# A change to a kernel

A Trainium2 kernel in Tile. Each change is traced through the code before it is run; then its result is given, and at the end why.

## The inputs

From the reference program:

~~~python
D_MODEL = 1024
BATCH = 1
SEQ = 256
DEPTH = 2
EPS = 1e-6
GLA_HEADS = 4
GLA_DK = 128
GLA_DV = 256
GLA_GATE_RANK = 16
GLA_GATE_TAU = 16.0
GLA_CHUNK = 64
GLA_PROJ = GLA_HEADS * (2 * GLA_DK + 2 * GLA_DV) + GLA_GATE_RANK
SWA_HEADS = 16
SWA_KV_HEADS = 4
SWA_GROUP = SWA_HEADS // SWA_KV_HEADS
SWA_HEAD_DIM = 64
SWA_WINDOW = 128
SWA_BLOCK = 128
ROT_DIM = SWA_HEAD_DIM // 4
ROPE_THETA = 500000.0
PEER_HEADS = 8
PEER_N_KEYS = 128
PEER_EXPERTS = PEER_N_KEYS * PEER_N_KEYS
PEER_TOPK = 16
PEER_QDIM = 256
PEER_BLOCK = 128
DEPTH_2 = 1
RET_HEADS = 4
RET_DK = 256
RET_DV = 256
RET_CHUNK = 128
MLA_HEADS = 8
MLA_NOPE = 128
MLA_ROPE = 64
MLA_V = 128
MLA_Q_LORA = 384
MLA_KV_LORA = 256
ATTN_BLOCK = 128
ROPE_THETA_2 = 10000.0
N_GROUPS = 4
EXPERTS_PER_GROUP = 8
TOP_K = 2
D_EXPERT = 256
RET_QK_W = RET_HEADS * RET_DK
RET_V_W = RET_HEADS * RET_DV
MLA_V_W = MLA_HEADS * MLA_V
IN_W = sum(SPLITS)
_drawn_inputs = setup_inputs
def setup_inputs(seed=0):
    out = dict(first_inputs(seed))
    for name, value in second_inputs(seed + 1).items():
        if name != "x":
            out[name + "_2"] = value
    return out
def setup_inputs(seed=0):
    import zlib
    import numpy as np
    out = dict(_drawn_inputs(seed))
    spreads = {}
    factors = {'norm_g': 3.077,
     'gla_b_g2': 3.75,
     'gla_norm_g': 5.56,
     'kv_mod_b': 4.792,
     'kv_norm_g': 8.0,
     'swa_sinks': 6.986,
     'norm1_2': 7.397,
     'norm2_2': 4.484,
     'q_norm_2': 8.0,
     'kv_norm_2': 8.0,
     'b_grp_2': 8.0,
     'b_exp_2': 6.089,
     'final_norm_2': 2.844}
    for name, (base, spread) in spreads.items():
        noise = np.random.default_rng([zlib.crc32(name.encode()), seed]).standard_normal(out[name].shape)
        drawn = base * np.exp(spread * noise) if base else spread * noise
        out[name] = __import__('jax').numpy.asarray(drawn.astype(out[name].dtype))
    for name, factor in factors.items():
        out[name] = (out[name] * factor).astype(out[name].dtype)
    return out
~~~

## The kernel

This version passes the check below. Parts that the changes do not touch are left out, as marked.

~~~python
import itertools
import math
from contextlib import ExitStack
import numpy as np
import concourse.bass as bass
import concourse.tile as tile
from concourse import mybir
from concourse._compat import with_exitstack
F32 = mybir.dt.float32
F32R = mybir.dt.float32r
I32 = mybir.dt.int32
U32 = mybir.dt.uint32
AFTER = mybir.DependencyInfo(mybir.DependencyClass.Sync, mybir.DependencyReason.DATA)
AF = mybir.ActivationFunctionType
OP = mybir.AluOpType
# ... lines 16 to 22 left out
STAIR_OFF = [sum(STAIR[:i]) for i in range(16)]
NCAND = sum(STAIR)
# ... lines 25 to 129 left out
class Prog:
    def __init__(self, ctx, tc, A, pages):
        self.ctx, self.tc, self.A, self.nc = ctx, tc, A, tc.nc
        nc = self.nc
        self.cp = ctx.enter_context(tc.tile_pool(name="cp", bufs=1))
# ... lines 135 to 148 left out
        self.ss, self.ss1 = [[None, None] for _ in range(2)], [[None, None] for _ in range(2)]
# ... lines 150 to 157 left out
        self.X = self.x8()
# ... lines 159 to 173 left out
    def temps(self, pool, bufs=4, width=1024):
# ... lines 175 to 179 left out
    def x8(self, dt=F32):
        return self.cp.tile([128, 2, D], dt, name="X", tag="X", bufs=1)
# ... lines 182 to 187 left out
    def fill(self, ahead):
        nc = self.nc
        while self.split_at < min(self.taken + ahead + 1, len(self.pages)):
            for src in self.pages[self.split_at + len(self.landed):self.split_at + 1 + self.early]:
                r = self.raw()[:, :src.shape[-1]]
                nc.sync.dma_start(r, src)
                self.landed.append(r)
            self.split_at += 1
            r = self.landed.pop(0)
# ... lines 197 to 205 left out
            self.ready.append((hi[:, :n], lo[:, :n]))
    def page(self, ahead=2):
        self.fill(ahead)
        self.taken += 1
        return self.ready.pop(0)
# ... lines 211 to 215 left out
    def proj_nat(self, act, K, N, outs, done=None):
        nn = (N + 511) // 512
        w = N // nn
        for o in outs:
            o.extend(self.bank("acc") for _ in range(nn))
        held = []
        for k in range(K):
            held.append(self.page(2 if done is None or k < K - 1 else 1))
            if done is not None and k == K - 2:
                continue
            for tb in range(2):
                t = slice(tb * 128, tb * 128 + 128)
                for n in range(nn):
                    c = slice(n * w, n * w + w)
# ... lines 230 to 232 left out
                    if done is not None and k == K - 1:
# ... lines 234 to 236 left out
    def proj_T(self, act, K, nchunk, outs, done=None, col=None):
        outs.extend(self.bank("acc") for _ in range((nchunk + 1) // 2))
        col = col or (lambda i: slice(i * 128, i * 128 + 128))
        held = []
        for k in range(K):
            held.append(self.page(2 if k < K - 1 else 1))
            if k == K - 2:
                continue
            for i in range(nchunk):
# ... lines 246 to 251 left out
                if k == K - 1 and done is not None and i % 2:
# ... lines 253 to 267 left out
    def work(self, n):
        for _ in range(n):
# ... lines 270 to 272 left out
    def drive(self, main, side=None):
        for _ in main:
            if side is not None:
# ... lines 276 to 301 left out
    def sums(self, tb, n, ss=None, src=None):
        if ss is None:
            ss = self.cp.tile([128, 1], F32, name="ss", tag="ss", bufs=12)
        self.ss[tb][n] = ss
        src = self.X[:, tb, n * 512:n * 512 + 512] if src is None else src
        self.nc.scalar.activation(self.tmp()[:, :512], src, AF.Square, accum_out=ss)
    def rows(self, tb, eng=None):
        e = eng or self.nc.vector
        for n in range(2):
            if self.ss[tb][n] is None:
# ... lines 312 to 335 left out
    def turned(self, tags=("tp", "tp", "tp", "gv")):
        nc = self.nc
        banks = [self.bank(t) for t in tags]
        for tb in range(2):
            if self.dg[tb] is None:
# ... lines 341 to 348 left out
    def affine(self, i, banks, a, sh, hi, lo, nch=8):
        nc = self.nc
        t = self.tmp()
        at = lambda x, j, k: x[:, (2 * j + k) * 256:(2 * j + k) * 256 + 256]
        def aff(j, k):
            c, o, b = 2 * (i + j) + k, at(t, j, k), banks[j][:, k * 256:k * 256 + 256]
            if j and sh is None:
# ... lines 356 to 358 left out
            elif sh is None:
# ... lines 360 to 373 left out
    def modulate(self, name, hi, lo, gain=None, banks=None):
        if gain is not None:
# ... lines 376 to 384 left out
    def gemv(self, cidx, w, h, ns, done):
        nc = self.nc
        acc = self.acc
        ps = self.bank("gv") if acc is None else None
# ... lines 389 to 393 left out
        for c in range(8):
# ... lines 395 to 397 left out
            if acc is None:
# ... lines 399 to 404 left out
        if acc is not None:
# ... lines 406 to 410 left out
        if acc is None:
            yield
            yield
    def mods(self, *names):
        nc, A = self.nc, self.A
        for nm in names:
# ... lines 417 to 422 left out
            ns = 2 if ng is None else 4
            m = None if ng is None else self.cp.tile([128, 2, 8], F32, name="mc_" + nm)
            for h in {"c": (0,), "d": (1,)}.get(nm[0], (0, 1)):
                def done(ps):
# ... lines 427 to 431 left out
                    if ng is None:
# ... lines 433 to 439 left out
                    cs = slice(4 * h, 4 * h + 4)
# ... lines 441 to 469 left out
    def residual(self, G, banks, tb, n, ss=None, turn=True):
        nc = self.nc
        c = slice(n * 512, n * 512 + 512)
# ... lines 473 to 477 left out
        if self.gnext is not None:
# ... lines 479 to 482 left out
        if turn and tb:
            self.diag(n, self.gnext is not None)
    def gla(self):
        nc, A, tc = self.nc, self.A, self.tc
        with tc.tile_pool(name="gp", bufs=1) as gp:
# ... lines 488 to 491 left out
            for _ in range(5):
# ... lines 493 to 499 left out
            for _ in range(4):
# ... lines 501 to 504 left out
            def start():
# ... lines 506 to 510 left out
                for _ in a0:
# ... lines 512 to 522 left out
            def gates():
# ... lines 524 to 566 left out
            def aside():
                yield from start()
                yield from gates()
# ... lines 570 to 586 left out
            def scores():
# ... lines 588 to 599 left out
                for h in range(4):
                    nc.tensor.transpose(pk[:, h * 128:h * 128 + 128], kk[:, h], self.ident)
                nc.scalar.copy(kn.rearrange("p a b -> p (a b)"), pk)
                yield
                for tb in range(2):
                    t = slice(tb * 128, tb * 128 + 128)
                    p1, p2 = self.bank("tp"), self.bank("tp")
                    for h in range(4):
                        nc.tensor.matmul(p1[:, h * 128:h * 128 + 128], lhsT=kt[:, h, t], rhs=qt[:, h, t],
                                         start=True, stop=True)
                        nc.tensor.matmul(p2[:64, h * 128:h * 128 + 128], lhsT=kd[:, h, tb * 128:tb * 128 + 64],
                                         rhs=qt[:, h, t], start=True, stop=True)
                    p1v = p1.rearrange("p (h c) -> p h c", h=4)
                    p2v = p2.rearrange("p (h c) -> p h c", h=4)
                    nc.vector.copy_predicated(sT[:, tb], tri[:, None, :].bitcast(I32).to_broadcast([128, 4, 128]), p1v)
                    nc.vector.tensor_copy(sT[:64, tb, :, 64:], p2v[:64, :, 64:])
                    yield
            def mixing():
                for i in range(2):
                    p = self.bank("tp")
                    for h in range(2):
                        nc.tensor.matmul(p[:, h * 256:h * 256 + 256], lhsT=kn[:, 2 * i + h], rhs=v[:, 0, 2 * i + h],
                                         start=True, stop=True)
                    nc.scalar.copy(st[:, 2 * i:2 * i + 2].rearrange("p a b -> p (a b)"), p)
                    yield
                for tb in range(2):
                    ps = []
                    for i in range(2):
                        p = self.bank("tp")
                        ps.append(p)
                        for hh in range(2):
                            h = 2 * i + hh
                            q = p[:, hh * 256:hh * 256 + 256]
                            nc.tensor.matmul(q, lhsT=sT[:, tb, h], rhs=v[:, tb, h], start=True, stop=tb == 0)
                            if tb:
                                nc.tensor.matmul(q, lhsT=qq[:, h], rhs=st[:, h], start=False, stop=True)
                            nc.scalar.activation(self.tmp()[:, :256], q, AF.Square,
                                                 accum_out=gss[:, tb * 4 + h:tb * 4 + h + 1])
                    r = self.rstd(gss[:, tb * 4:tb * 4 + 4], 256, 4)
                    for h in range(4):
                        nc.vector.tensor_scalar(o[:, tb, h], ps[h // 2][:, (h % 2) * 256:(h % 2) * 256 + 256],
                                                r[:, h:h + 1], None, op0=OP.mult)
                    yield
                    yield
            pv = [[], []]
            self.drive(self.proj_nat(act, 8, 1024, pv, lambda tb, n: nc.scalar.copy(
                v[:, tb, 2 * n:2 * n + 2].rearrange("p a b -> p (a b)"), pv[tb][n])), side)
            pv = [[], []]
            def gate(tb, n):
                if tb == n == 0:
                    for _ in side:
                        pass
                t = self.tmp()[:, :512]
                nc.scalar.activation(t, pv[tb][n], AF.Silu)
                d = o[:, tb, 2 * n:2 * n + 2].rearrange("p a b -> p (a b)")
                nc.vector.tensor_tensor(d, d, t, OP.mult)
            self.drive(self.proj_nat(act, 8, 1024, pv, gate), side)
            oh, ol = big("oh", F32R), big("ol", F32R)
            banks = []
            self.transpose_to(lambda tb: o[:, tb].rearrange("p a b -> p (a b)"),
                              lambda c0, n, b: banks.append(b.rearrange("p k t -> p (k t)")), tag="tp4")
            for i in (0, 2):
                self.affine(i, banks[i:i + 2], lambda c: self.glan[:, c % 2:c % 2 + 1], None, oh, ol)
            self.need("c0")
            G = self.gbcast("c0", gp.tile([128, 1024], F32, name="G"))
            y = [[], []]
            self.drive(self.proj_nat((oh, ol), 8, 1024, y, lambda tb, n: self.residual(G, y, tb, n)))
            for _ in self.zq:
                pass
            self.need("b0")
            self.acc, self.graw, self.bg, self.rate = None, self.raw, self.later, 0
    def peer(self, l, mcname, rate=0.0, due=(), fuse=False):
        nc, A, tc = self.nc, self.A, self.tc
        with tc.tile_pool(name=f"ap{l}", bufs=1) as ap:
            W = ap.tile([128, 128, 256], F32, name="A")
            flat = W.rearrange("p a b -> p (a b)")
            turn_ = [0]
            def tmp():
                i = turn_[0] = (turn_[0] + 1) % 8
                return flat[:, (16 + 4 * i) * 256:(20 + 4 * i) * 256]
# ... lines 680 to 687 stand in the diff
            xd = self.dp.tile([128, 2, D], F32, name="xd")
            nc.sync.dma_start(xd, self.X)
            self.rate, self.due = 0, due
            qT = W[:, 74:90, :]
            subk = W[:, 73].rearrange("p (s n) -> p s n", s=2)
            nc.sync.dma_start(subk, A["subk"][:, l])
            S0 = flat[:, 90 * 256:106 * 256].rearrange("p (b h s n) -> p b h s n", b=2, h=8, s=2)
            for g in range(2):
                bk = []
                self.drive(self.proj_T((xh, xl), 8, 8, bk, lambda i: nc.scalar.copy(
                    qT[:, g * 8 + 2 * i:g * 8 + 2 * i + 2], bk[i].rearrange("p (a b) -> p a b", a=2))), rest)
            def topk():
                for tb in range(2):
                    for hp in range(4):
                        b = self.bank("tp")
                        for j in range(4):
                            nc.tensor.matmul(b[:, j * 128:j * 128 + 128],
                                             lhsT=qT[:, hp * 4 + j, tb * 128:tb * 128 + 128],
                                             rhs=subk[:, j % 2], start=True, stop=True)
                        nc.scalar.copy(S0[:, tb, 2 * hp:2 * hp + 2].rearrange("p h s n -> p (h s n)"), b)
                        yield 0.1
                base = 106 * 256
                pos = [base]
                def take(*shape, dt=F32):
                    n = int(np.prod(shape))
                    v = flat[:, pos[0]:pos[0] + n]
                    pos[0] += n
                    if dt != F32:
                        v = v.bitcast(dt)
                    if len(shape) == 2:
                        v = v.rearrange("p (a b) -> p a b", a=shape[0])
                    elif len(shape) == 3:
                        v = v.rearrange("p (a b c) -> p a b c", a=shape[0], b=shape[1])
                    return v
                V, I, If = take(2, 8, 16), take(2, 8, 16, dt=U32), take(2, 8, 16)
                cand, E = take(8, NCAND), take(8, NCAND)
                CV, CI, CIf = take(8, 16), take(8, 16, dt=U32), take(8, 16)
                oh, Ev = take(3, 16, NCAND), take(8, 16)
                i1, i2, g = take(8, 16), take(8, 16), take(8, 16)
                sm, s2 = take(8), take(2, 128)
                nc.vector.tensor_tensor(s2[:, 0], self.ident, self.iota, OP.mult)
                nc.vector.tensor_reduce(tok, s2[:, 0], axis=AX.X, op=OP.add)
                def top16(src, tmp, v, i):
                    nc.vector.max(v[:, 0:8], src)
                    nc.vector.max_index(i[:, 0:8], v[:, 0:8], src)
                    nc.vector.match_replace(tmp, v[:, 0:8], src, -3.0e38)
                    nc.vector.max(v[:, 8:16], tmp)
                    nc.vector.max_index(i[:, 8:16], v[:, 8:16], tmp)
                def best(h):
                    for k in (h, h + 1):
                        top16(cand[:, k], s2[:, 0, :NCAND], CV[:, k], CI[:, k])
                        yield 1.3
                    nc.vector.tensor_copy(CIf[:, h:h + 2], CI[:, h:h + 2])
                    yield 0.9
                def numbers(h):
                    for k in (h, h + 1):
                        x = oh[:, k % 3]
                        nc.vector.tensor_tensor(x, self.iota[:, None, :NCAND].to_broadcast([128, 16, NCAND]),
                                                CIf[:, k, :, None].to_broadcast([128, 16, NCAND]), OP.is_equal)
                        yield 1.0
                        nc.vector.tensor_tensor(x, x, E[:, k:k + 1, :].to_broadcast([128, 16, NCAND]), OP.mult)
                        yield 1.0
                def total(h):
                    for k in (h, h + 1):
                        nc.vector.tensor_reduce(Ev[:, k], oh[:, k % 3], axis=AX.X, op=OP.add)
                        yield 1.0
                for tb in range(2):
                    for h in range(8):
                        for s in range(2):
                            top16(S0[:, tb, h, s], s2[:, s], V[:, s, h], I[:, s, h])
                            yield 1.7
                    nc.vector.tensor_copy(If, I)
                    nc.vector.tensor_scalar(If[:, 0], If[:, 0], 128.0, None, op0=OP.mult)
                    yield 1.5
                    for i in range(9):
                        n, o = STAIR[i], STAIR_OFF[i]
                        if i < 8:
                            sl = slice(o, o + n)
                            for dst, src in ((cand, V), (E, If)):
                                nc.vector.tensor_tensor(dst[:, :, sl], src[:, 1, :, 0:n],
                                                        src[:, 0, :, i:i + 1].to_broadcast([128, 8, n]), OP.add)
                        else:
                            for dst, src in ((cand, V), (E, If)):
                                nc.vector.tensor_tensor(dst[:, :, o:o + 8], src[:, 0, :, 8:16],
                                                        src[:, 1, :, 0:1].to_broadcast([128, 8, 8]), OP.add)
                        yield 0.4
                    w = g if tb else gate
                    for h in range(0, 8, 2):
                        yield from best(h)
                        yield from numbers(h)
                        yield from total(h)
                        p = slice(h, h + 2)
                        nc.vector.tensor_tensor(w[:, p], CV[:, p], CV[:, p, 0:1].to_broadcast([128, 2, 16]),
                                                OP.subtract)
                        nc.scalar.activation(w[:, p], w[:, p], AF.Exp)
                        if tb:
                            continue
                        nc.vector.scalar_tensor_tensor(row[:, p], Ev[:, p], 128.0,
                                                       tok[:, 0:1, None].to_broadcast([128, 2, 16]),
                                                       op0=OP.mult, op1=OP.add)
                        yield 0.2
                        nc.vector.tensor_reduce(sm[:, p], w[:, p], axis=AX.X, op=OP.add)
                        nc.vector.reciprocal(sm[:, p], sm[:, p])
                        nc.vector.tensor_tensor(w[:, p], w[:, p], sm[:, p, None].to_broadcast([128, 2, 16]), OP.mult)
                        todo.extend((k, j) for k in (h, h + 1) for j in range(16))
                        yield 0.3
                    if tb == 0:
                        continue
                    nc.vector.tensor_scalar(i1, Ev, 1.0 / 128, -127.0 / 256, op0=OP.mult, op1=OP.add)
                    nc.vector.tensor_scalar(i1, i1, 12582912.0, -12582912.0, op0=OP.add, op1=OP.add)
                    nc.vector.scalar_tensor_tensor(i2, i1, -128.0, Ev, op0=OP.mult, op1=OP.add)
                    nc.vector.tensor_reduce(sm, g, axis=AX.X, op=OP.add)
                    nc.vector.reciprocal(sm, sm)
                    nc.vector.tensor_tensor(g, g, sm[:, :, None].to_broadcast([128, 8, 16]), OP.mult)
                    yield 7.0
                    b = self.bank("tp")
                    for j, src in enumerate((i1, i2, g)):
                        nc.tensor.transpose(b[:, j * 128:j * 128 + 128], src.rearrange("p a b -> p (a b)"), self.ident)
                    nc.scalar.copy(IT, b[:, :384].rearrange("p (a b) -> p a b", a=3))
            todo, sent = [], {}
            def scatter(h, j):
                nc.gpsimd.nop()
                d = nc.gpsimd.indirect_dma_start(
                    out=gtab, out_offset=bass.IndirectOffsetOnAxis(ap=row[:, h, j:j + 1], axis=0),
                    in_=gate[:, h, j:j + 1], in_offset=None, compute_op=OP.add).ins
                for k, ds in sent.items():
                    for q in ds:
                        if j == 0 and k == h - 1:
                            tc.add_manual_dep(d, q.name, AFTER, reason="the same rows")
                        else:
                            tc.declare_no_dep(d, q, reason="one head, or behind a head's first")
                sent.setdefault(h, []).append(d)
            tk = topk()
            credit = 0.0
            NG, I0 = 32, 90
            gx = None
# ... lines 824 to 843 stand in the diff
                ob = onehot(q)
                for j in range(2):
                    t = 2 * q + j
                    nc.scalar.activation(ob[:, 1, j], self.iota, AF.Abs, scale=-1.0, bias=IT[:, 1, t:t + 1])
                    nc.vector.tensor_scalar(ob[:, 0, j], self.iota, IT[:, 0, t:t + 1], IT[:, 2, t:t + 1],
                                            op0=OP.is_equal, op1=OP.mult)
                nc.scalar.activation(ob[:, 1], ob[:, 1], AF.Relu, scale=-1.0, bias=1.0)
            def gmul(q4, m):
                b = self.bank("tp")
                bv = b.rearrange("p (j e) -> p j e", j=4)
                for j in range(4):
                    ob = onehot(2 * q4 + j // 2)
                    nc.tensor.matmul(bv[:, j], lhsT=ob[:, 1, j % 2], rhs=ob[:, 0, j % 2], start=True, stop=True)
                    if j % 2 and 2 * q4 + j // 2 + 4 < 64:
                        ghot(2 * q4 + j // 2 + 4)
                ts = slice(128 + 4 * q4, 132 + 4 * q4)
                be = bv.rearrange("p j e -> p e j")
                if m < 128:
                    nc.scalar.copy(W[:, m:, ts], be[:, m:])
                nc.vector.tensor_tensor(W[:, :m, ts], W[:, :m, ts], be[:, :m], OP.mult)
            def wsplit(g):
                t = self.act8() if g else self.x8(F32R).rearrange("p b (a t) -> p (b a) t", t=256)
                hi, lo = t[:, :4], t[:, 4:]
                self.split(W[:, 4 * g:4 * g + 4], hi, lo)
                return hi, lo
            nq = 0
            self.nlo = 0
            for i in range(128):
# ... lines 872 to 880 stand in the diff
                    credit += 1.6 if todo or sent else 2.1
                elif i == I0 - 2:
                    assert sum(tk) == 0
                    gx = self.x8().rearrange("p a b -> p (a b)")
                    for q in range(4):
                        ghot(q)
                o = self.bank("acc")[:, :256]
                for c in range(8):
                    self.mm3(o, hi[:, c], lo[:, c], xh[:, c], xl[:, c], c == 0, c == 7)
                tq = 4 * nq
                nc.scalar.activation(W[:, i, :(128 if tq else 256)], o[:, :(128 if tq else 256)], AF.Gelu)
                if tq:
                    tmp = gt[:, i % 2]
                    nc.scalar.activation(tmp[:, :tq], o[:, 128:128 + tq], AF.Gelu)
                    nc.vector.tensor_tensor(W[:, i, 128:128 + tq], W[:, i, 128:128 + tq], tmp[:, :tq], OP.mult)
                if 0 < tq < 128:
                    nc.scalar.activation(W[:, i, 128 + tq:], o[:, 128 + tq:], AF.Gelu)
                if i >= I0:
                    want = min(NG, -(-NG * (i - I0 + 1) // (126 - I0)))
# ... lines 900 to 908 stand in the diff
            def vmm(i, tb, w, p):
                t = slice(tb * 128, tb * 128 + 128)
                for n in range(2):
                    c = slice(n * 512, n * 512 + 512)
                    self.mm3(acc[tb][n], w[0][:, i % 4, t], w[1][:, i % 4, t], p[0][:, c], p[1][:, c], i == 0, i == 127)
            held = []
            for i in range(128):
                if i % 4 == 0:
                    w = pw
# ... lines 918 to 926 stand in the diff
                if i == 60:
                    self.need(f"d{l}")
                    G = self.gbcast(f"d{l}", flat[:, 48 * 256:52 * 256])
                if i == 118:
                    self.need(*self.due)
                    self.rate = 0
                    self.X = self.x8()
                    nc.sync.dma_start(self.X, xd)
                    if fuse:
                        self.gnext = flat[:, 52 * 256:56 * 256]
                        nc.sync.dma_start(self.gnext, bass.AP(tensor=A["fng"].tensor, offset=A["fng"].offset,
                                                              ap=[[0, 128], [1, D]]))
                held.append((i, p))
                if i == 126:
                    continue
                for tb in range(2):
                    t = slice(tb * 128, tb * 128 + 128)
                    for n in range(2):
                        c = slice(n * 512, n * 512 + 512)
                        for k, (hi, lo) in held:
                            self.mm3(acc[tb][n], w[0][:, k % 4, t], w[1][:, k % 4, t], hi[:, c], lo[:, c],
                                     k == 0, k == 127)
                        if i == 127:
                            self.residual(G, acc, tb, n)
                held = []
                self.tick()
            self.acc, self.gnext, self.graw = None, None, self.raw
    def rope_tab(self, pool):
        nc, A = self.nc, self.A
        inv8 = pool.tile([128, 8], F32, name="inv8")
        nc.sync.dma_start(inv8, A["cst"][:, 768:776])
        pi = pool.tile([128, 2], I32, name="pi")
        nc.sync.dma_start(pi, A["pos"], allow_slow_non_contiguous=True)
        pf = pool.tile([128, 2], F32, name="pf")
        nc.vector.tensor_copy(pf, pi)
        t = pool.tile([128, 4, 2, 8], F32, name="ang")
        r, k, co, si = (t[:, i] for i in range(4))
        nc.vector.tensor_tensor(r, pf[:, :, None].to_broadcast([128, 2, 8]),
                                inv8[:, None, :].to_broadcast([128, 2, 8]), OP.mult)
        tp = 2 * math.pi
        nc.vector.tensor_scalar(k, r, 1.0 / tp, 12582912.0, op0=OP.mult, op1=OP.add)
        nc.vector.tensor_scalar(k, k, -12582912.0, None, op0=OP.add)
        c1 = 6.28125
        c2 = float(np.float32(np.round((tp - c1) * 2.0 ** 22) / 2.0 ** 22))
        c3 = float(np.float32(tp - c1 - c2))
        for c in (c1, c2, c3):
            nc.vector.scalar_tensor_tensor(r, k, -c, r, op0=OP.mult, op1=OP.add)
        nc.vector.tensor_scalar(r, r, math.pi, -math.pi, op0=OP.min, op1=OP.max)
        nc.scalar.activation(si, r, AF.Sin)
        nc.scalar.activation(co, r, AF.Abs)
        nc.vector.tensor_scalar(co, co, -1.0, math.pi / 2, op0=OP.mult, op1=OP.add)
        nc.scalar.activation(co, co, AF.Sin)
        return co, si
    def rope8(self, x, nh, co, si, pool, tag):
        nc = self.nc
        t = pool.tile([128, 4, nh, 8], F32, name="rope8", tag=tag, bufs=2)
        a, b = x[:, :, 0:8], x[:, :, 8:16]
        c, s = (v[:, None, :].to_broadcast([128, nh, 8]) for v in (co, si))
        tt = nc.vector.tensor_tensor
        tt(t[:, 0], a, c, OP.mult)
        tt(t[:, 1], b, s, OP.mult)
        tt(t[:, 2], b, c, OP.mult)
        tt(t[:, 3], a, s, OP.mult)
        tt(a, t[:, 0], t[:, 1], OP.subtract)
        tt(b, t[:, 2], t[:, 3], OP.add)
    def pipeline(self, n, stages, side=False):
        depth = max(s for s, _ in stages)
        for step in range(n + depth):
            for s, f in stages:
                if 0 <= step - s < n:
                    f(step - s)
            yield
    def swa(self, due=()):
        nc, A, tc = self.nc, self.A, self.tc
        self.need("kv", "a1")
        with tc.tile_pool(name="sp", bufs=1) as sp:
            self.temps(sp, 4)
            hi, lo = self.act8(), self.act8()
            h2, l2 = (sp.tile([128, 8, 256], F32R, name=n) for n in ("h2", "l2"))
            banks = self.turned()
# ... lines 1007 to 1062 left out
            def scores(i):
                d = it[i]
                nb, g = d["nb"], d["g"]
                nk, t, h4 = 1 + nb, slice(nb * 128, nb * 128 + 128), slice(4 * g, 4 * g + 4)
                m, neg = mx[:, nb, 0], mx[:, nb, 1]
                s = d["s"] = sp.tile([128, 4, 256], F32, name="s", tag="s", bufs=4)
                for z in range(2):
# ... lines 1070 to 1074 left out
                    for kb in range(nk):
                        mask = caus if kb == nb else prev
                        ks = slice(kb * 128, kb * 128 + 128)
# ... lines 1078 to 1083 left out
            def exps(i):
                d = it[i]
                nb, g, s = d["nb"], d["g"], d["s"]
                nk, h4 = 1 + nb, slice(4 * g, 4 * g + 4)
# ... lines 1088 to 1094 left out
            def norms(i):
                d = it[i]
                nb, g, s = d["nb"], d["g"], d["s"]
                nk, h4 = 1 + nb, slice(4 * g, 4 * g + 4)
# ... lines 1099 to 1105 left out
            def turns(i):
                d = it[i]
                d["P"] = []
                for kb in range(1 + d["nb"]):
# ... lines 1110 to 1116 left out
                    d["P"].append(P)
            def values(i):
                d = it[i]
                nb, g = d["nb"], d["g"]
                po = d["po"] = self.bank("acc")
                for kb in range(1 + nb):
                    for z in range(2):
                        nc.tensor.matmul(po[64 * z:64 * z + 64, :256], lhsT=v[:, kb, g],
                                         rhs=d["P"][kb][:, z * 256:z * 256 + 256], start=kb == 0, stop=kb == nb)
            def evac(i):
                d = it[i]
                nb, g = d["nb"], d["g"]
                t = slice(nb * 128, nb * 128 + 128)
# ... lines 1130 to 1132 left out
            for _ in self.pipeline(8, [(4, evac), (3, turns), (0, scores), (1, exps), (1, norms), (3, values)]):
# ... lines 1134 to 1138 left out
            for _ in self.zq:
                pass
            self.acc, self.graw = None, self.raw
    def final(self, i, out):
        nc, A, tc = self.nc, self.A, self.tc
        with tc.tile_pool(name=f"fp{i}", bufs=1) as fp:
# ... lines 1145 to 1147 left out
            for tb in range(2):
# ... lines 1149 to 1151 left out
                for n in range(2):
                    x = self.X[:, tb, n * 512:n * 512 + 512]
                    nc.vector.scalar_tensor_tensor(x, x, r, g[:, n * 512:n * 512 + 512], op0=OP.mult, op1=OP.mult)
                    if out is not None:
                        nc.sync.dma_start(out[tb][:, n * 512:n * 512 + 512], x)
    def mix(self, due=(), fuse=False):
        nc, A, tc = self.nc, self.A, self.tc
        tt = nc.vector.tensor_tensor
        with tc.tile_pool(name="mo", bufs=1) as mo:
# ... lines 1161 to 1165 left out
            g2 = [big("g0"), big("g1")]
# ... lines 1167 to 1172 left out
            def ahead():
                for n in (1, 1, 1, 1, 1, 1, 1, 1, 1, 1, 1, 1, 1, 1):
                    for _ in range(n):
# ... lines 1176 to 1178 left out
                for n in (2, 2, 3, 3, 6):
                    for _ in range(n):
# ... lines 1181 to 1201 left out
    def branches(self, mi, big, act, oh, ol, gate, due, fuse, rest):
# ... lines 1203 to 1206 left out
        most, wide = (x.rearrange("p a b -> p (a b)") for x in gate)
# ... lines 1208 to 1243 left out
        def latents():
# ... lines 1245 to 1259 left out
            self.transpose_to(lambda tb: cs[:, tb], lambda c0, n, b: banks.append(b.rearrange("p k t -> p (k t)")), 5)
# ... lines 1261 to 1288 left out
        def queries():
            for g in range(2):
                bk, pq = [self.bank("acc") for _ in range(2)], self.bank("acc")
                for k in range(3):
# ... lines 1293 to 1296 left out
                    for tb in range(2):
                        t = slice(tb * 128, tb * 128 + 128)
# ... lines 1299 to 1306 left out
        def keys():
            for g in range(2):
                bk, pv = [self.bank("acc") for _ in range(2)], [self.bank("acc") for _ in range(2)]
                for k in range(2):
# ... lines 1311 to 1315 left out
                    for tb in range(2):
                        t = slice(tb * 128, tb * 128 + 128)
# ... lines 1318 to 1333 left out
        def scores(i):
            d = it[i]
            nb, hp = d["nb"], d["hp"]
            nk, t, h2 = 1 + nb, slice(nb * 128, nb * 128 + 128), slice(2 * hp, 2 * hp + 2)
# ... lines 1338 to 1345 left out
            for kb in range(nk):
                ks = slice(kb * 128, kb * 128 + 128)
# ... lines 1348 to 1355 left out
        def exps(i):
# ... lines 1357 to 1363 left out
            h2 = slice(2 * hp, 2 * hp + 2)
# ... lines 1365 to 1378 left out
        def values(i):
            d = it[i]
            nk = 1 + d["nb"]
            po = d["po"] = self.bank("tp")
            for j in range(2):
                for kb in range(nk):
                    nc.tensor.matmul(po[:, j * 128:j * 128 + 128], lhsT=v[:, kb, 2 * d["hp"] + j], rhs=d["P"][:, j, kb],
                                     start=kb == 0, stop=kb == nk - 1)
        def evac(i):
            d = it[i]
            t, h2 = slice(d["nb"] * 128, d["nb"] * 128 + 128), slice(2 * d["hp"], 2 * d["hp"] + 2)
            self.evac_split(d["po"][:, :256].rearrange("p (c t) -> p c t", c=2), oh[:, h2, t], ol[:, h2, t])
        attn = self.pipeline(8, [(3, evac), (2, turns), (0, scores), (1, exps), (2, values)])
# ... lines 1392 to 1398 left out
        for _ in attn:
# ... lines 1400 to 1408 left out
        def retention():
            def decayed(nb, h):
                t = slice(nb * 128, nb * 128 + 128)
# ... lines 1412 to 1452 left out
        for w in range(2):
            bk = []
            self.drive(self.proj_T(act, 8, 8, bk, lambda i: nc.scalar.activation(
                gate[w][:, 2 * i:2 * i + 2], bk[i].rearrange("p (a b) -> p a b", a=2), AF.Sigmoid)), ret)
        for _ in ret:
# ... lines 1458 to 1460 left out
    def expert_page(self):
        g, k, h = self.elist.pop(0)
# ... lines 1463 to 1478 left out
        self.eready.append(t.rearrange("p (j n) -> p j n", j=2))
    def expert(self):
        while len(self.eready) < len(ERING) and self.elist:
            self.expert_page()
        p = [self.eready.pop(0) for _ in range(2)]
# ... lines 1484 to 1500 left out
    def route(self, mp, xT, rs, then):
# ... lines 1502 to 1504 left out
        gate = mp.tile([128, 2, 4, 8], F32, name="gate")
# ... lines 1506 to 1518 left out
        ix = mp.tile([128, 2, 2, 8], U32, name="rti")
        ixf = mp.tile([128, 2, 2, 8], F32, name="rtif")
        iota = self.iota[:, :8]
        def one(tb):
# ... lines 1523 to 1568 left out
            tt(gate[:, tb], oh[:, :4, None].to_broadcast([128, 4, 8]), b[:, None, :].to_broadcast([128, 4, 8]), OP.mult)
        for _ in itertools.zip_longest(one(0), one(1)):
            pass
        return [x.rearrange("p b g e -> p b (g e)") for x in (gate, mask)]
    def moe(self):
        nc, A, tc = self.nc, self.A, self.tc
        tt = nc.vector.tensor_tensor
        if self.rt is None:
            self.ep = {t: self.right(t) for t in ("ew", "ez")}
            self.rt = self.right("rt")
            for _ in self.router():
                pass
        with tc.tile_pool(name="ep", bufs=1) as mp:
# ... lines 1582 to 1591 left out
            for tb in range(2):
# ... lines 1593 to 1602 left out
                rs.append(r)
            for tb in range(2):
                xn.append(mp.tile([128, 1024], F32, name=f"xn{tb}"))
                nc.scalar.activation(xn[tb], self.X[:, tb], AF.Copy, scale=rs[tb])
            acc = [[self.bank("acc") for _ in range(2)] for _ in range(2)]
# ... lines 1608 to 1610 left out
            gate, mask = self.route(mp, xT, rs, lambda: [carry(0, n) for n in range(2)])
# ... lines 1612 to 1620 left out
            def prep(g):
                es = slice(4 * g, 4 * g + 4)
# ... lines 1623 to 1625 left out
                tt(P[:, 1], P[:, 0], gate[:, :, es, None].to_broadcast([128, 2, 4, 32]), OP.mult)
                Pv = P.rearrange("p w b e s -> p w b (e s)")
                xg = mp.tile([128, 8, 128], F32, name="xg", tag="xg", bufs=1)
                for h in range(2):
                    b = self.bank("tp")
                    for k in range(4):
                        c = slice((4 * h + k) * 128, (4 * h + k) * 128 + 128)
# ... lines 1633 to 1649 left out
            def hidden(xg):
                b = self.bank("gv")
                for k in range(8):
                    w = self.expert()
                    for j in range(4):
                        s = slice(32 * j, 32 * j + 32)
# ... lines 1656 to 1660 left out
            def output(g, hd, PT, acc, done):
# ... lines 1662 to 1675 left out
                for n in range(2):
                    c = slice(n * 512, n * 512 + 512)
                    for k in range(2):
                        for j in range(4):
                            s = slice(32 * j, 32 * j + 32)
# ... lines 1681 to 1686 left out
            def done(tb, n):
                x, p = self.X[:, tb, n * 512:n * 512 + 512], acc[tb][n]
                if self.out is None:
# ... lines 1690 to 1725 left out
            if self.out is None:
# ... lines 1727 to 1738 left out
def program(ctx, tc, A, out, stages=STAGES):
# ... lines 1740 to 1742 left out
    early = {"gla": (), "peer0": ("b0",), "swa": ("kv", "a1", "c1"), "peer1": ("b1",), "mix": ("a2", "c2"),
             "moe": ("b2", "d2")}.get(stages[0], ())
# ... lines 1745 to 1747 left out
    with tc.tile_pool(name="first", bufs=1) as pool:
        P.temps(pool, 2)
        for _ in P.mods(*early):
# ... lines 1751 to 1803 left out
~~~

## The check

Each version is built for the chip and then run in the instruction-level simulator with its race detector on. The run must end, and the outputs must be finite and agree with the reference within bounds. A version can fail by a data race, a semaphore race, a deadlock, NaN or inf, wrong values, a read of memory that it has not written, or a refusal by the build. The simulator fills memory that was never written with NaN and refuses most reads of bytes that still belong to an earlier tile. Tile gives a tile its slot at its first write; tiles of one tag take their slots in the order in which the code first writes them, while other ready work may be reordered; a deadlock over slots is found when the kernel is built.

## Change 1, to the kernel above

~~~diff
--- before.py
+++ after.py
@@ -680,8 +680,9 @@
             self.tmp = tmp
             xh, xl = self.act8(), self.act8()
             rest = self.modulate(mcname, xh, xl)
-            row = ap.tile([128, 8, 16], U32, name="row")
-            gate = ap.tile([128, 8, 16], F32, name="gate")
+            rg = ap.tile([128, 2, 128], F32, name="rg")
+            row, gate = (rg[:, i].rearrange("p (a b) -> p a b", a=8) for i in range(2))
+            row = row.bitcast(U32)
             tok = ap.tile([128, 1], F32, name="tok")
             gtab = self.gd[l]
             IT = ap.tile([128, 3, 128], F32, name="IT")
@@ -824,20 +825,30 @@
             gt = ap.tile([128, 2, 128], F32, name="gt")
             g0 = ap.tile([128, 2, 128], F32, name="g0")
             gview = gtab.rearrange("(g a p t) o -> g p a (t o)", a=4, p=128, t=128)
-            gring = []
-            def gated(g):
-                w = W[:, 4 * g:4 * g + 4, :128]
-                if g == 3:
-                    x = self.x8().rearrange("p b (a t) -> p (b a) t", t=128)
-                    gring.extend(x[:, 4 * k:4 * k + 4] for k in range(4))
-                for k in range(2 if g < 3 else 1):
-                    n = slice(2 * k, 2 * k + 2) if g < 3 else slice(0, 4)
-                    t = g0 if g < 3 else gring[g % 4]
-                    d = nc.gpsimd.dma_start(t, gview[g][:, n]).ins
-                    if g == k == 0:
-                        for q in sum(sent.values(), []):
-                            tc.add_manual_dep(d, q.name, AFTER, reason="gates")
-                    nc.vector.tensor_tensor(w[:, n], w[:, n], t, OP.mult)
+            slots = {}
+            def gload(g, k=None, slot=None):
+                if k is None:
+                    if g == 3:
+                        slots["x"] = self.x8().rearrange("p b (a t) -> p (b a) t", t=128)
+                    n, t = slice(0, 4), slots["x"][:, g % 4 * 4:g % 4 * 4 + 4]
+                else:
+                    n, t = slice(2 * k, 2 * k + 2), slot
+                d = nc.sync.dma_start(t, gview[g][:, n]).ins
+                if g == k == 0:
+                    for q in sum(sent.values(), []):
+                        tc.add_manual_dep(d, q.name, AFTER, reason="gates")
+                slots[g, k] = W[:, 4 * g + n.start:4 * g + n.stop, :128], t
+            def gmult(g, k=None):
+                w, t = slots.pop((g, k))
+                nc.vector.tensor_tensor(w, w, t, OP.mult)
+            uplan = {121: [(gload, 0, 0, g0)], 122: [(gload, 0, 1, rg)], 124: [(gmult, 0, 0)],
+                     125: [(gmult, 0, 1), (gload, 1, 0, g0)], 126: [(gload, 1, 1, rg)]}
+            vplan = {0: [(gmult, 1, 0), (gmult, 1, 1), (gload, 2, 0, g0), (gload, 2, 1, rg)],
+                     3: [(gmult, 2, 0), (gmult, 2, 1)], 4: [(gload, 3)], 5: [(gload, 4)]}
+            for g in range(5, 32):
+                vplan.setdefault(4 * g - 11, []).append((gload, g))
+            for g in range(3, 32):
+                vplan.setdefault(4 * g - 4, []).append((gmult, g))
             def onehot(q):
                 return gx[:, q % 4 * 512:q % 4 * 512 + 512].rearrange("p (s j e) -> p s j e", s=2, j=2)
             def ghot(q):
@@ -872,9 +883,7 @@
                 self.lo_every = 0 if todo or sent else 2
                 hi, lo = (x.rearrange("p (c e) -> p c e", c=8) for x in self.page())
                 if i == 127:
-                    gated(0)
                     pw = wsplit(0)
-                    gated(1)
                 if i < I0 - 2:
                     while credit > 0:
                         credit -= next(tk, 1000.0)
@@ -900,9 +909,11 @@
                     while nq < want:
                         gmul(nq, i + 1)
                         nq += 1
-                for _ in range(2 if i < 120 else 128):
+                for _ in range(2 if i < 118 else 128):
                     if todo:
                         scatter(*todo.pop(0))
+                for f, *x in uplan.get(i, ()):
+                    f(*x)
             assert len(sum(sent.values(), [])) == 128 and nq == NG
             self.lo_every = 2
             acc = [[self.bank("acc") for _ in range(2)] for _ in range(2)]
@@ -918,9 +929,8 @@
                 p = self.page(2 if i < 127 else 1)
                 if i % 4 == 1 and i + 3 < 128:
                     pw = wsplit(i // 4 + 1)
-                if i % 4 == 2 and i < 115:
-                    for g in [(2,), (3,), (4, 5)][i // 4] if i < 12 else (i // 4 + 3,):
-                        gated(g)
+                for f, *x in vplan.get(i, ()):
+                    f(*x)
                 if i == 24:
                     ring = itertools.cycle([flat[:, k * 256:k * 256 + 1024] for k in (8, 12, 16, 20)])
                     self.acc, self.graw, self.rate = flat[:, :1024], lambda: next(ring), rate
~~~

### Trace

1. The diff, hunk by hunk.
 - Hunk 1: tiles `row` (U32) and `gate` (F32) become two views of one tile `rg` [128, 2, 128] F32; `row` is bitcast to U32.
 - Hunk 2: `gated` splits into `gload` (DMA, moved from gpsimd to sync) and `gmult` (vector). Slots are `g0`, `rg` and four quarters of an X-tag tile. `uplan` and `vplan` give the trips.
 - Hunk 3: the two `gated` calls at i == 127 go.
 - Hunk 4: the scatter flush moves from i = 120 to i = 118; `uplan` runs at the end of each first-loop trip.
 - Hunk 5: `vplan` runs in the second loop, after `wsplit`.

2. Shapes in hunk 1. `rg[:, i]` is [128, 128], which rearranges to [128, 8, 16], 512 bytes per partition each. The sum equals the two old tiles, so space does not grow. `row[:, p]` and `row[:, h, j:j + 1]` slice a 3-D view as before. U32 and F32 both have 4 bytes. Writers are unchanged: `scalar_tensor_tensor(row[:, p], ...)` and the Exp chain on `w = gate` for tb = 0. Heads h and h + 1 write disjoint columns of both halves. All of it is written before `todo.extend`, so no scatter reads unwritten bytes.

3. Does `rg` get overwritten while scatters still read it? `scatter` reads `row[:, h, j:j + 1]` and `gate[:, h, j:j + 1]`. The last are popped by i = 118 at the latest, under `range(2 if i < 118 else 128)`. `todo` can no longer grow then, because `assert sum(tk) == 0` stands at i = 88. `(gload, 0, 1, rg)` runs at i = 122 and writes bytes that all 128 scatters read, so it carries a write-after-read wait on each. The `declare_no_dep` calls pair scatters only with scatters. The question closes with the tile's own tracking.

4. Are the table reads ordered behind the scatters' accumulates? The Trainium skill's DMA page says queue order does not order DMAs and that the completion semaphore must be waited for.
 - `gload(0, 0)` at i = 121 gets `add_manual_dep(d, q.name, AFTER, ...)` for all of `sent`, which is full by i = 118.
 - `gload(0, 1)` has no manual dependency, but step 3's wait on `rg` requires all scatters to be complete.
 - `gload(1, 0)` reuses `g0` after `gmult(0, 0)`, and `gload(1, 1)` reuses `rg` after `gmult(0, 1)`. Group 2 follows group 1 likewise.
 - Groups 3 and up write an X tile whose slot frees only after group 0's matmuls. Those follow `wsplit(0)`, the multiplies and the first loads.
 Every load is therefore ordered behind the scatters.

5. Is the sync DMA legal? gtab, `g0`, `rg` and X are used as fp32, so there is no cast or accumulate, which that page reserves for gpsimd. `gview[g][:, n]` is [128, 2, 128] or [128, 4, 128], matching each slot, with 128 contiguous elements per run and 128 partitions outermost. The descriptor count is far below 65,535 per engine.

6. Slots and trips, early groups.
 - i = 121 loads (0,0) into `g0`; i = 122 loads (0,1) into `rg`; i = 124 multiplies W rows 0-1; i = 125 multiplies rows 2-3 and reloads `g0` with (1,0); i = 126 reloads `rg` with (1,1).
 - i = 127 runs `wsplit(0)`, after both multiplies.
 - Second loop, i = 0: (1,0) and (1,1) are multiplied, then (2,0) and (2,1) load. `wsplit(1)` is at i = 1.
 - i = 3 multiplies group 2; `wsplit(2)` is at i = 5.
 Every key popped was stored, and each `W` group is multiplied once.

7. Groups 3 to 31. `gmult(g)` runs at 4g − 4 and `wsplit(g)` at 4g − 3. For g = 3 that is 8 then 9; for g = 17, 64 then 65; for g = 31, 120 then 121. Loads are at 4, 5 and then 4g − 11: g = 5 at 9, g = 17 at 57, g = 31 at 113. A quarter is reused by g + 4 at 4g + 5, nine trips after `gmult(g)`. `slots["x"]` is [128, 16, 128], and `g % 4 * 4` reaches 12, so 12:16 fits. W rows 4g to 4g + 3 are at most 124 to 127.

8. Does the X tile of group 3 collide with `wsplit(0)`? `wsplit(0)` takes `self.x8(F32R)`, read by the matmuls of trips 0 to 3. `gload(3)` first writes the next X tile at trip 4, after those reads in the code. `gx` ended with `gmul` at i = 124, where `want` reaches 32. The order of first writes is gx, wsplit(0), group ring.

9. Now the far end of X. At i == 118 the code does `self.X = self.x8()` and `nc.sync.dma_start(self.X, xd)`, with `tag="X", bufs=1`. The group ring is still to be read by `gmult(31)` at trip 120. The old code finished its last group at i = 114. Is this a deadlock, or a read of a reused slot?
 - A tile's release depends on all of its accessors, `gmult(31)` included, so the new X cannot take the slot before that multiply. No stale read follows.
 - For a cycle, `gmult(31)` must need the new X. Its operands are `W[:, 124:128, :128]`, complete since i = 127 of the first loop, and the quarter loaded at trip 113.
 - The new X is next read by `self.residual(G, acc, tb, n)` at i == 127. The vector work printed for trips 118 to 120 does not read X.

10. Could queue order close that cycle anyway? If sync stood at the blocked X load, page loads written later would sit behind it, and page splits might stand before `gmult(31)` on vector. The depth `self.early` is in left-out lines. However, a load without a slot is not ready work, and other ready work may be placed before it. `gmult(31)` is ready once trip 113's load lands and depends on no later page. Page loads use other tiles. The scheduler can place the multiply, release the ring, then place the X load. The dependency graph has no cycle.

11. Could the sync queue block elsewhere? `gload(0, 0)` waits for the scatters, which need `row`, `gate`, gpsimd and earlier writes of `gtab`. `gload(3)` waits for matmuls of trips 0 to 3, whose pages were requested earlier. Neither wait depends on a later sync load.

12. Other overlaps with W. At i = 24 scratch takes pages 0-3 and 8-23, and groups 0 to 5 were split by trip 17. At i = 60 `G` takes pages 48-51, group 12, split at trip 45. At 118 `gnext` takes pages 52-55, group 13, split at trip 49. `gmul` touches only columns 128 and up, disjoint from `gmult`'s `:128`. The multiplies keep their operands and values, so the numbers do not change.

13. Weighing. The shared tile, the table ordering and the ring indices all close. The riskiest new access is `gmult(31)` at trip 120, reading an X tile after its successor's first write in code at trip 118. It closes because that successor waits for the multiply, and the multiply needs only `gload(31)` and finished W rows. The remaining doubt is a slot deadlock in the builder. The forecast is that the version passes.

Verdict before the run: it passes the check (chance of passing: 73 in 100).

### Result

The version deadlocked.

~~~text
DeadlockException: Deadlock detected!
Tile X_10150 (needed by I-10151, InstDMACopy from kernel.py::944) is waiting for a slot of tag 'X' (without tag= or offset=, a tile's tag is its name) of pool 'cp' (bufs=1); all of that tag's slots are held by X_7791.
If the tiles on a line above must be live at the same time, raise bufs= for their tag or give some of them another tag.
  line 1810, in kernel: with tile.TileContext(nc) as tc:
~~~

## Trying a fix

Step 9 found the fault and answered it wrongly. X_10150 is the tile made by `self.X = self.x8()` at trip 118; I-10151 at line 944 is its load from `xd`. The one X slot is held by X_7791, likely the group ring, whose last reader `gmult(31)` is written only at trip 120. A repair can put that read before line 944 in the code; moving the multiply leaves the load of X and its time before `residual` alone.

~~~diff
--- before.py
+++ after.py
@@ -849,5 +849,5 @@
                 vplan.setdefault(4 * g - 11, []).append((gload, g))
             for g in range(3, 32):
-                vplan.setdefault(4 * g - 4, []).append((gmult, g))
+                vplan.setdefault(min(4 * g - 4, 118), []).append((gmult, g))
             def onehot(q):
                 return gx[:, q % 4 * 512:q % 4 * 512 + 512].rearrange("p (s j e) -> p s j e", s=2, j=2)
~~~

Only group 31 moves, from trip 120 to 118, where `vplan` runs before the new X is made. Its load is at trip 113, its W rows are complete, and `wsplit(31)` still follows at 121. Group 30 stays at 116. The ring then has no accessor written after its successor, as in the passing version. No tile grows. The remaining risk is a race that the build stop hid, around `rg` or the table loads now issued from sync. Chance of passing: 80 in 100.

The patched version passed the check.

The patched version passed, which confirms that `gmult(31)`, written at trip 118 ahead of `self.x8()` in that trip, cures the fault; it was not run on a chip. The run does not show which edge closed the cycle. Group 31's load at 113 now has five trips before its multiply, not seven; the change otherwise stands. "likely the group ring" rested on code order, and the pass fits it.

## Why change 1 failed

The deciding rule comes from the message together with the order in the code: with one slot per tag, a tile waits until its holder is released, and a release waits for the holder's last reader. Here that reader was written two trips after the write that needed the slot.

The message does not print the rest of the cycle. Before the change, `i < 115` protected these lines: the last `gated(31)` ran at trip 114.

On a chip. The build stops while the instructions are being ordered, so no program exists and nothing reaches a chip.

The trace in hindsight. Step 9 found the right pair, trips 118 and 120 on tag `X` with `bufs=1`, and also noted that the old code ended at 114. Its sentence "For a cycle, `gmult(31)` must need the new X" was too narrow, because the order of a queue or of the slots can also close a cycle without any read of the new X by the multiply. Step 10 raised queue order and then dismissed it. "The scheduler can place the multiply, release the ring, then place the X load" assumed that a multiply written later would be placed past a blocked slot request. Nothing printed guarantees that: the check says only that other ready work may be reordered, and that slot deadlocks are found when the kernel is built. "The dependency graph has no cycle" left out the engine order and slot order that step 10 itself had raised in its previous sentences.

Step 13 repeated the false closure. The patched version keeps every other trip of the plan and passes, which supports the trip counts, slots and shapes of steps 2, 6 and 7.

To carry over. When a change moves the last use of a tile, or the first write of a later tile of its tag, check that this use still stands in the code before the first write that needs its slot. With `bufs=1` that is the first write of the next tile of the tag. A use written later need not deadlock, since other ready work may be reordered, but do not rely on the scheduler to move it past the blocked write.
